# A change to a kernel

A Trainium2 kernel in raw Bass. Each change is traced through the code before it is run; then its result is given, and at the end why.

## The inputs

From the reference program:

~~~python
D_MODEL = 1024
BATCH = 1
SEQ = 256
DEPTH = 2
HEAD_DIM = 64
N_HEADS_A = 8
N_HEADS_B = 8
MOBA_BLOCK = 256
MOBA_TOPK = 3
MOBA_QCHUNK = 32
DILATED_PAIRS = ((128, 1), (512, 4), (2048, 16))
BAND_BLOCK = 128
ROPE_THETA = 10000.0
GDN_QK_HEADS = 8
GDN_V_HEADS = 16
GDN_HEAD_DIM = 128
GDN_CONV = 4
GDN_CHUNK = 64
N_EXPERTS = 32
N_GROUPS = 4
EXPERTS_PER_GROUP = N_EXPERTS // N_GROUPS
TOP_K = 2
D_FF_EXPERT = 512
MOE_BLOCK = 256
LN_EPS = 1e-5
NORM_EPS = 1e-6
NEG = -1e30
N_EVEN = (DEPTH + 1) // 2
N_ODD = DEPTH // 2
AB_HEADS = N_HEADS_A + N_HEADS_B
AB_IN = 3 * AB_HEADS * HEAD_DIM
AB_OUT = AB_HEADS * HEAD_DIM
GDN_QK = GDN_QK_HEADS * GDN_HEAD_DIM
GDN_V = GDN_V_HEADS * GDN_HEAD_DIM
GDN_CONV_CH = 2 * GDN_QK + GDN_V
GDN_IN = GDN_CONV_CH + GDN_V + 2 * GDN_V_HEADS
DEEPNORM_ALPHA = (2.0 * DEPTH) ** 0.25
DEEPNORM_BETA = (8.0 * DEPTH) ** -0.25
kernel_name = "moba_dilated_gdn_grouped_moe_deepnorm"
f32 = jnp.float32
_drawn_inputs = setup_inputs
def setup_inputs(seed: int = 0) -> dict:
    key = jax.random.key(seed)
    ks = jax.random.split(key, 20)
    def nrm(k, shape, scale):
        return jax.random.normal(k, shape, f32) * scale
    beta = DEEPNORM_BETA
    dt = jnp.exp(jax.random.uniform(ks[6], (N_ODD, GDN_V_HEADS), f32, math.log(1e-3), math.log(1e-1)))
    return {
        "x": nrm(ks[0], (BATCH, SEQ, D_MODEL), 1.0),
        "ab_w_in": nrm(ks[1], (N_EVEN, D_MODEL, AB_IN), D_MODEL ** -0.5),
        "ab_w_out": nrm(ks[2], (N_EVEN, AB_OUT, D_MODEL), beta * AB_OUT ** -0.5),
        "gdn_w_in": nrm(ks[3], (N_ODD, D_MODEL, GDN_IN), D_MODEL ** -0.5),
        "gdn_conv_w": nrm(ks[4], (N_ODD, GDN_CONV, GDN_CONV_CH), GDN_CONV ** -0.5),
        "gdn_a_log": jnp.log(jax.random.uniform(ks[5], (N_ODD, GDN_V_HEADS), f32, 1.0, 16.0)),
        "gdn_dt_bias": dt + jnp.log(-jnp.expm1(-dt)),
        "gdn_norm_g": 1.0 + nrm(ks[7], (N_ODD, GDN_HEAD_DIM), 0.02),
        "gdn_w_out": nrm(ks[8], (N_ODD, GDN_V, D_MODEL), beta * GDN_V ** -0.5),
        "mix_ln_g": 1.0 + nrm(ks[9], (DEPTH, D_MODEL), 0.02),
        "mix_ln_b": nrm(ks[10], (DEPTH, D_MODEL), 0.02),
        "router_w": nrm(ks[11], (D_MODEL, N_EXPERTS), D_MODEL ** -0.5),
        "router_bias": nrm(ks[12], (N_EXPERTS,), 0.01),
        "moe_w1": nrm(ks[13], (DEPTH, N_EXPERTS, D_MODEL, D_FF_EXPERT), D_MODEL ** -0.5),
        "moe_w3": nrm(ks[14], (DEPTH, N_EXPERTS, D_MODEL, D_FF_EXPERT), D_MODEL ** -0.5),
        "moe_w2": nrm(ks[15], (DEPTH, N_EXPERTS, D_FF_EXPERT, D_MODEL), beta * D_FF_EXPERT ** -0.5),
        "ffn_ln_g": 1.0 + nrm(ks[16], (DEPTH, D_MODEL), 0.02),
        "ffn_ln_b": nrm(ks[17], (DEPTH, D_MODEL), 0.02),
    }
def setup_inputs(seed=0):
    import zlib
    import numpy as np
    out = dict(_drawn_inputs(seed))
    spreads = {}
    factors = {'gdn_norm_g': 8.0}
    for name, (base, spread) in spreads.items():
        noise = np.random.default_rng([zlib.crc32(name.encode()), seed]).standard_normal(out[name].shape)
        drawn = base * np.exp(spread * noise) if base else spread * noise
        out[name] = __import__('jax').numpy.asarray(drawn.astype(out[name].dtype))
    for name, factor in factors.items():
        out[name] = (out[name] * factor).astype(out[name].dtype)
    return out
~~~

## The kernel

This version passes the check below. Parts that the changes do not touch are left out, as marked.

~~~python
from contextlib import ExitStack
import numpy as np
import concourse.bass as bass
from concourse import mybir
F32 = mybir.dt.float32
BF16 = mybir.dt.bfloat16
I32 = mybir.dt.int32
U32 = mybir.dt.uint32
U8 = mybir.dt.uint8
ALU = mybir.AluOpType
ACT = mybir.ActivationFunctionType
AX = mybir.AxisListType.X
P = 128
D = 1024
SEQ = 256
NT = SEQ // P
DJ = D // P
HALF = 512
# ... lines 19 to 21 left out
DH = 64
# ... lines 23 to 26 left out
C = 64
# ... lines 28 to 34 left out
ROW_BANKS = (2, 4)
LEVELS = 6
# ... lines 37 to 43 stand in the diff
QK_BANKS = (6, 3)
O_BANK = 7
# ... lines 46 to 53 left out
RING = 6
UNIT_ATT = 0
# ... lines 56 to 64 left out
N_CONST = _at
# ... lines 66 to 93 left out
class Own:
    def __init__(self, eng, sem):
        self.eng, self.sem, self.n, self.loop = eng, sem, 0, None
# ... lines 97 to 99 left out
    def wait(self):
        self.eng.wait_ge(self.sem, self.n if self.loop is None else self.loop + self.n)
    def link(self, ins):
        self(ins)
        self.wait()
def build(nc, a, out):
    with ExitStack() as ctx:
        def sb(name, shape, dt=F32):
            return ctx.enter_context(nc.sbuf_tensor(name, shape, dt))
        def sem(name):
            return ctx.enter_context(nc.semaphore(name))
        ring = sb("ring", [P, RING, DJ, HALF])
        x = sb("x", [P, NT, D])
        xT = sb("xT", [P, DJ, SEQ])
        y = sb("y", [P, NT, D])
        arena = sb("arena", [P, 72 * 256])
        const = sb("const", [P, N_CONST])
# ... lines 117 to 126 stand in the diff
        psum = [ctx.enter_context(nc.psum_tensor(f"bank{i}", [P, HALF], F32)) for i in range(8)]
        def k(name):
            at, w = COLS[name]
            return const[:, at:at + w]
        ident = k("ident")
        def area(kb, shape, dt=F32, size=4):
            n = int(np.prod(shape)) * size // 4
            at = int(kb * 256)
            v = arena[:, at:at + n]
            if dt != F32:
                v = v.bitcast(dt)
            if len(shape) == 1:
                return v
            names = "abcde"[:len(shape)]
            sizes = {n_: s for n_, s in zip(names[1:], shape[1:])}
            return v.rearrange(f"p ({' '.join(names)}) -> p {' '.join(names)}", **sizes)
# ... lines 143 to 152 left out
        row_sum = area(46.125, [4, NT])
        xs = area(0, [NT, 3, DJ, P], BF16, 2)
# ... lines 155 to 169 stand in the diff
            nonlocal route_at
            n = int(np.prod(shape)) // (2 if dt == BF16 else 1)
# ... lines 172 to 213 left out
        cw = sb("cw", [P, P])
        cw_in = area(58, [P])
        wba = area(58.5, [DJ, 48])
        ab = area(68, [8])
# ... lines 218 to 226 stand in the diff
        xT_ps, xT_sb = sem("xT_ps"), sem("xT_sb")
        y_sb, var_sb, rstd_sb = sem("y_sb"), sem("var_sb"), sem("rstd_sb")
        mix_ps = sem("mix_ps")
        proj_ps, rope_sb, v_sb, tr_ps, qkT_sb = (sem(n) for n in ("proj_ps", "rope_sb", "v_sb", "tr_ps", "qkT_sb"))
        s_ps, s_read, max_sb, exp_sb, p_sb = (sem(n) for n in ("s_ps", "s_read", "max_sb", "exp_sb", "p_sb"))
        pT_ps, pT_sb, o_ps, oT_sb = (sem(n) for n in ("pT_ps", "pT_sb", "o_ps", "oT_sb"))
        lgT_ps, lgT_sb, lg_ps, sc_sb, a_sb, rank_ps = (
            sem(n) for n in ("lgT_ps", "lgT_sb", "lg_ps", "sc_sb", "a_sb", "rank_ps"))
        part_act, left_sb, xs_sb, flag_sb = sem("part_act"), sem("left_sb"), sem("xs_sb"), sem("flag_sb")
        cw_ps, cw_sb = sem("cw_ps"), sem("cw_sb")
        ba_ps, ba_exp, ba_ab, ba_sp, gc_sb, col_ps, col_sb, col_exp = (
            sem(n) for n in ("ba_ps", "ba_exp", "ba_ab", "ba_sp", "gc_sb", "col_ps", "col_sb", "col_exp"))
        cv_ps, xc_sb, cv_sb, ce_sb, si_sb, sq_sb, ss_ps, qk_sb, vt_ps, vt_sb = (
            sem(n) for n in ("cv_ps", "xc_sb", "cv_sb", "ce_sb", "si_sb", "sq_sb", "ss_ps", "qk_sb", "vt_ps", "vt_sb"))
        row_ps, dm_sb, dt_sb, kk_ps, att_sb = (sem(n) for n in ("row_ps", "dm_sb", "dt_sb", "kk_ps", "att_sb"))
        ly_ps, ly_sb, tl_ps, tri_sb, tt_ps, tt_sb = (
            sem(n) for n in ("ly_ps", "ly_sb", "tl_ps", "tri_sb", "tt_ps", "tt_sb"))
# ... lines 244 to 273 left out
        fast = [Moe(fast_sems), Moe(fast_sems, 1, NE)]
        more = [Moe(moe_sems("more0")), Moe(moe_sems("more1"))]
        more_full = [[sem(f"more{layer}_full{i}") for i in range(RING)] for layer in range(2)]
        block = ctx.enter_context(nc.Block())
        def rows(w, cols):
            return w[:, cols].rearrange("(p j) n -> p j n", j=DJ)
        def tiles(w, cols):
            return w[:, cols].rearrange("(c p) n -> p c n", p=P)
        def expert_parts(layer, e):
            w1 = a["moe_w1"][layer, bass.ds(e, 1)].rearrange("a (p j) f -> (a p) j f", j=DJ)
            w3 = a["moe_w3"][layer, bass.ds(e, 1)].rearrange("a (p j) f -> (a p) j f", j=DJ)
            w2 = a["moe_w2"][layer, bass.ds(e, 1)].rearrange("a (h p c) n -> (a p) h (c n)", h=2, c=2)
# ... lines 286 to 289 left out
        def _(sp):
# ... lines 291 to 304 left out
            def load(u, src):
                if u >= RING:
                    sp.wait_ge(*consumed(u - RING))
                sp.dma_start(ring[:, u % RING], src).then_inc(slot_full[u % RING], 16)
            def part(m, slot):
                dst = ring[:, slot]
                return dst.rearrange("p (h q) n -> p h (q n)", h=2) if m == 2 else dst
            def load_experts(layer, u0):
# ... lines 313 to 318 left out
                with sp.Fori(1, NE // 2) as i:
                    for b in range(2):
                        for m, src in enumerate(expert_parts(layer, i * 2 + b)):
                            u = u0 + 3 * b + m
                            sp.wait_ge((s.w1_used, s.h_ps, s.y_ps)[m], i * 2 + (b - 1 + s.e))
                            sp.dma_start(part(m, u % RING), src).then_inc(slot_full[u % RING], 16)
            def load_more(layer):
                s = more[layer]
                sp.wait_ge(flag_sb, layer + 1)
                over = sp.value_load(flag[0:1, layer, 0:1])
                with sp.If(over > CAP):
                    sp.wait_ge(fast[layer].y_ps, NE + fast[layer].e)
                    for n in range(2):
                        for m, src in enumerate(expert_parts(layer, n)):
                            sp.dma_start(part(m, 3 * n + m), src).then_inc(more_full[layer][3 * n + m], 16)
                    with sp.Fori(1, (NIT - NE) // 2) as i:
                        for b in range(2):
                            e = (i * 2 + b) % NE
                            for m, src in enumerate(expert_parts(layer, e)):
                                sp.wait_ge((s.w1_used, s.h_ps, s.y_ps)[m], i * 2 + (b - 1 + s.e))
                                sp.dma_start(part(m, 3 * b + m), src).then_inc(more_full[layer][3 * b + m], 16)
                    sp.wait_ge(s.y_ps, NIT - NE)
# ... lines 341 to 352 stand in the diff
            load_more(0)
            for u in range(12):
                load(UNIT_GDN + u, rows(a["gdn_w_in"][0], slice(u * HALF, (u + 1) * HALF)))
# ... lines 356 to 361 left out
            for t in range(NT):
                sp.wait_ge(x_ready, 7 + t)
                sp.dma_start(out[0, t * P:(t + 1) * P, :], x[:, t]).then_inc(out_done, 16)
            sp.wait_ge(out_done, 16 * NT)
        @block.gpsimd
        def _(pool):
            def load_ln(n, g, b):
                pool.dma_start(lnp[:, 0], g.partition_broadcast(P)).then_inc(ln_in, 16)
                pool.dma_start(lnp[:, 1], b.partition_broadcast(P)).then_inc(ln_in, 16)
            def parts(layer):
                for t in range(NT):
                    pool.wait_ge(part_act, 4 * layer + t + 1)
                    nc.gpsimd.tensor_tensor(out=res[:, t].rearrange("p (j q) -> p j q", j=DJ),
                                            in0=x[:, t].rearrange("p (q j) -> p j q", j=DJ), in1=xs[:, t, 0],
                                            op=ALU.subtract).then_inc(left_sb, 1)
                for t in range(NT):
# ... lines 378 to 386 stand in the diff
            pool.dma_start(rbias[:], a["router_bias"].partition_broadcast(P)).then_inc(small_in, 16)
            pool.dma_start(norm_g[:], a["gdn_norm_g"][0].partition_broadcast(P)).then_inc(small_in, 16)
            pool.wait_ge(x_ready, 2)
            load_ln(1, a["ffn_ln_g"][0], a["ffn_ln_b"][0])
# ... lines 391 to 397 stand in the diff
            pool.dma_start(ab[32:48, 0:1], a["gdn_dt_bias"].rearrange("o h -> h o")).then_inc(gdn_in, 16)
            pool.dma_start(ab[32:48, 1:2], a["gdn_a_log"].rearrange("o h -> h o")).then_inc(gdn_in, 16)
            pool.wait_ge(x_ready, 4)
            for n in range(2):
                nc.gpsimd.memset(xc[:, n, :, 0:TAPS - 1], 0.0).then_inc(init, 1)
            pool.wait_ge(ident_in, 16)
            pool.wait_ge(col_ps, 1)
            pool.wait_ge(cw_ps, 1)
            for h in range(GH):
                if h == 4:
                    pool.wait_ge(tr2_ps, 16)
                nc.gpsimd.tensor_copy(triT[:, h % 4], ident.unsqueeze(1).to_broadcast([P, NC_, P])).then_inc(init, 1)
# ... lines 410 to 412 left out
            load_ln(3, a["ffn_ln_g"][1], a["ffn_ln_b"][1])
            parts(1)
# ... lines 415 to 429 stand in the diff
                            last = transpose(psum[b][:, jj * SEQ + t * P:jj * SEQ + (t + 1) * P], x[:, t, j::DJ], ident)
# ... lines 431 to 437 stand in the diff
                qk = [n for n in range(6) if order[n][1] < 2]
# ... lines 439 to 446 stand in the diff
                                pe.wait_ge(v_sb, 2 * (n // 3 - 1) + t + 1)
# ... lines 448 to 453 stand in the diff
                        last.then_inc(proj_ps, 1)
                def transpose_qk(n, t):
# ... lines 456 to 462 left out
                def scores(h):
# ... lines 464 to 468 left out
                    part = slice(e * DH, (e + 1) * DH)
# ... lines 470 to 479 left out
                def values(h):
# ... lines 481 to 487 left out
                    col = slice(h * DH, (h + 1) * DH)
# ... lines 489 to 523 left out
                for t in range(NT):
                    for h in range(2):
                        output(t, h, range(PAIRS // 2, PAIRS)).then_inc(mix_ps, 1)
            def router(layer):
                pe.wait_ge(small_in, 64)
                transpose_x(1 + 2 * layer)
                for j in range(DJ):
                    pe.wait_ge(xT_sb, 4 * (1 + 2 * layer) + j // 2 + 1)
                    last = mm(psum[4][0:NE, 0:SEQ], rw[:, j], xT[:, j], start=(j == 0), stop=(j == DJ - 1))
                last.then_inc(lgT_ps, 1)
                pe.wait_ge(lgT_sb, layer + 1)
# ... lines 535 to 543 stand in the diff
                mm(r[:, NE:2 * NE], ones_b[:], both_b[:, 0], start=True, stop=False)
                mm(r[:, NE:2 * NE], upper_b[:], both_b[:, 1], start=False, stop=True)
                mm(r[:, 2 * NE:3 * NE], ones_b[:], both_b[:, 0], start=True, stop=False)
                mm(r[:, 2 * NE:3 * NE], ones_b[:], both_b[:, 1], start=False, stop=True).then_inc(rank_ps, 1)
            def gather(s, b, wait):
                pe.wait_ge(s.pick, wait + s.e)
                for j in range(DJ):
                    for t in range(NT):
                        for part in range(3):
                            mm(psum[4][:, j * CAP:(j + 1) * CAP], xs[:, t, part, j], pick[:, b, t],
                               start=(t == 0 and part == 0), stop=(t == NT - 1 and part == 2))
                for t in range(NT):
# ... lines 556 to 608 stand in the diff
                pe.wait_ge(flag_sb, layer + 1)
# ... lines 610 to 620 stand in the diff
                    if n >= 2:
                        pe.wait_ge(xc_sb, n - 1)
# ... lines 623 to 665 left out
                for n in range(18):
# ... lines 667 to 689 left out
                    if n == 4:
                        pe.wait_ge(gc_sb, 1)
                        for w in range(2):
                            src = gT[0:16, 2] if w else gcT[:]
# ... lines 694 to 700 left out
                for half in range(2):
# ... lines 702 to 773 left out
                    def finish(g):
# ... lines 775 to 782 left out
                        if c < NC_ - 1:
# ... lines 784 to 786 left out
                            for e in range(2):
                                part = slice(e * C, (e + 1) * C)
# ... lines 789 to 843 left out
        def _(act):
            do = nc.scalar.activation
            own = Own(act, own_act)
            def copy(o, i, **kw):
                return do(o, i, ACT.Copy, **kw)
# ... lines 849 to 858 left out
            def attention():
# ... lines 860 to 874 left out
                for s in range(TURNS):
# ... lines 876 to 888 left out
                    if m is not None:
# ... lines 890 to 892 left out
                        copy(pT[:, m % 2], psum[2][:, 0:384]).then_inc(pT_sb, 1)
                    m = head_at(s - 4)
                    if m is not None and m % 2:
                        act.wait_ge(o_ps, m + 1)
                        copy(oT[:, m // 2], psum[O_BANK][:, 0:SEQ]).then_inc(oT_sb, 1)
            def moe(layer):
                evacuate_xT(1 + 2 * layer)
                for t in range(NT):
                    act.wait_ge(x_ready, 4 * layer + 1 + t)
                    copy(xs[:, t, 0], x[:, t].rearrange("p (q j) -> p j q", j=DJ)).then_inc(part_act, 1)
                act.wait_ge(lgT_ps, layer + 1)
                copy(lgT[0:NE], psum[4][0:NE, 0:SEQ]).then_inc(lgT_sb, 1)
                act.wait_ge(lg_ps, layer + 1)
                do(scores.rearrange("p t e -> p (t e)"), psum[5][:, 0:NT * NE], ACT.Exp, scale=-1.0).then_inc(sc_sb, 1)
                for t in range(NT):
                    act.wait_ge(left_sb, 2 * layer + t + 1)
                    copy(xs[:, t, 1], res[:, t].rearrange("p (j q) -> p j q", j=DJ)).then_inc(part_act, 1)
# ... lines 910 to 920 stand in the diff
                with act.If(over > CAP):
                    experts(more[layer], NIT - NE)
                with act.Else():
                    act.nop()
            def gdn():
                evacuate_xT(2)
                def decays(half, n):
# ... lines 928 to 930 left out
                    do(sdec[:, h], rowv[:, :, :, C - 1], ACT.Exp).then_inc(dt_sb, 1)
                    do(ty[:, n], ty[:, n], ACT.Exp).then_inc(dt_sb, 1)
                    if n == 3:
                        dec = gcol[:, 5].rearrange("p (c h) -> p c h", h=GH)[:, :, 4 * half:4 * half + 4]
                        do(dec, dec, ACT.Exp).then_inc(dec_exp, 1)
                for n in range(18):
                    if 1 <= n <= 16:
# ... lines 938 to 940 left out
                        do(ce[:, (n - 1) % 2], cv[:, (n - 1) % 2], ACT.Tanh, scale=0.5).then_inc(ce_sb, 1)
                    if n < 16:
                        act.wait_ge(cv_ps, n + 1)
# ... lines 944 to 950 stand in the diff
                        act.wait_ge(cw_ps, 1)
                        copy(cw[:], psum[7][:, 0:P]).then_inc(cw_sb, 1)
                        act.wait_ge(ba_ps, 1)
                        do(gT[0:16, 4], psum[3][0:16, 0:SEQ], ACT.Exp, scale=-1.0).then_inc(ba_exp, 1)
                        do(ab[32:48, 2:3], ab[32:48, 1:2], ACT.Exp).then_inc(ba_exp, 1)
                        act.wait_ge(ba_ab, 1)
                        own.link(do(gT[32:48, 1], gT[32:48, 1], ACT.Exp))
                        do(gT[32:48, 1], gT[32:48, 1], ACT.Ln, bias=1.0).then_inc(ba_sp, 1)
                    if 2 <= n < 10:
# ... lines 960 to 963 left out
                        do(sq[:, m % 2], gq[:, m // 4, 2 * (m % 4):2 * (m % 4) + 2], ACT.Square).then_inc(sq_sb, 1)
                    if 4 <= n < 12 and n % 2 == 0:
# ... lines 966 to 968 left out
                        for i in range(2):
                            act.wait_ge(ss_ps, m + i + 1)
                            own(do(rn[:, i].rearrange("p a b -> p (a b)"), psum[2 + 2 * i][:], ACT.Ln, bias=eps[:],
                                   scale=0.25))
# ... lines 973 to 980 left out
                    if n >= 10:
                        h = n - 10
                        act.wait_ge(vt_ps, h + 1)
                        copy(vtok[:, :, h], psum[6 + h % 2][:].rearrange("p (c d) -> p c d", c=NC_),
                             scale=0.5).then_inc(vt_sb, 1)
# ... lines 986 to 1030 left out
                for i in range(10):
                    if i < 8:
# ... lines 1033 to 1035 left out
                        do(zt[:, i % 4], psum[Z_BANKS[i % 4]][:], ACT.Tanh, scale=0.5).then_inc(z_exp, 1)
                    if i >= 2:
# ... lines 1038 to 1040 left out
                        for hh in range(2):
                            dst = goT[:, 2 * (2 * zz + hh):2 * (2 * zz + hh) + 2, 2 * cp * C:2 * (cp + 1) * C]
                            ins = copy(dst.rearrange("p e (c i) -> p c e i", c=2),
                                       psum[2 + m % 2][:, 2 * hh * P:2 * (hh + 1) * P].rearrange(
                                           "p (c e i) -> p c e i", c=2, e=2))
                            if hh:
# ... lines 1047 to 1073 stand in the diff
                            own(ins)
                def scaled(t):
# ... lines 1076 to 1079 left out
                    own.link(v.tensor_scalar(out=w, in0=w, scalar1=-0.5, scalar2=1.5, op0=ALU.mult, op1=ALU.add))
                    own.link(v.tensor_tensor(out=r, in0=r, in1=w, op=ALU.mult))
                    v.scalar_tensor_tensor(out=x[:, t], in0=y[:, t], scalar=r, in1=lnp[:, 1], op0=ALU.mult,
# ... lines 1083 to 1090 stand in the diff
                                                         in1=psum[(0 if n else ATT_OUT) + 2 * h + t][:],
                                                         op0=ALU.mult, op1=ALU.add)
                            if h:
                                ins.then_inc(y_sb, 1)
                                dve.wait_ge(y_sb, 2 * n + t + 1)
                            else:
# ... lines 1097 to 1103 stand in the diff
                    if t == 0 and n % 2 == 0:
                        own.wait()
                        scaled(0)
                own.wait()
                for t in range(NT if n % 2 else 1):
                    scaled(t if n % 2 else 1)
            def attention():
                dve.wait_ge(const_in, 16)
                cos = k("cos").rearrange("p (t a h d) -> p t a h d", t=NT, a=1, h=1)
                sin = k("sin").rearrange("p (t a h d) -> p t a h d", t=NT, a=1, h=1)
                def rotate(i):
                    n, t = 3 * (i // 4) + i // 2 % 2, i % 2
                    dve.wait_ge(proj_ps, 2 * n + t + 1)
                    if i >= 2:
                        dve.wait_ge(tr_ps, i - 1)
                    src = psum[4 + t][:].rearrange("p (a d) -> p a d", d=32)
# ... lines 1120 to 1164 left out
            def route(layer):
                iota = k("iota")
# ... lines 1167 to 1212 left out
                own.wait()
                dve.wait_ge(rank_ps, layer + 1)
                own(v.tensor_reduce(out=cnt, in_=psum[6][:, 2 * NE:3 * NE], axis=AX, op=ALU.max))
                own.link(v.scalar_tensor_tensor(out=t32, in0=psum[6][:, 0:2 * NE].rearrange("p (t e) -> p t e", t=NT),
                                                scalar=1.0, in1=both, op0=ALU.add, op1=ALU.mult))
# ... lines 1218 to 1224 stand in the diff
                o2 = Own(dve, s.own)
                o2.n = s.o
                def picks(n, b):
# ... lines 1228 to 1239 stand in the diff
                dve.sem_inc(s.gpt, 1)
                picks(0, 0)
                dve.wait_ge(s.gathered, 1 + s.e)
# ... lines 1243 to 1249 stand in the diff
                        o2.n, o2.loop = n0 + per * b, i * (2 * per)
# ... lines 1251 to 1268 stand in the diff
                    turn(i, False)
                turn(steps // 2 - 1, True)
            def moe(layer):
                route(layer)
                experts(fast[layer], NE, 0)
                dve.wait_ge(flag_sb, layer + 1)
                over = dve.value_load(flag[0:1, layer, 0:1])
# ... lines 1276 to 1283 stand in the diff
                dve.wait_ge(gdn_in, 80)
                hi = slice(32, 48)
                own.link(v.tensor_scalar(out=gT[hi, 0], in0=psum[3][hi, 0:SEQ], scalar1=ab[hi, 0:1], scalar2=None,
                                         op0=ALU.add))
# ... lines 1288 to 1297 left out
                for c in range(NC_):
                    col = slice(c * C, (c + 1) * C)
# ... lines 1300 to 1303 left out
                def decays(half, n):
# ... lines 1305 to 1315 left out
                    for e in range(2):
                        part = slice(e * C, (e + 1) * C)
# ... lines 1318 to 1324 left out
                for n in range(18):
# ... lines 1326 to 1343 left out
                    if n < 16:
# ... lines 1345 to 1348 left out
                        for tap in range(TAPS):
                            for i in range(2):
                                ch = 2 * n + i
                                wt = cw[:, tap * 32 + ch:tap * 32 + ch + 1]
                                src = xc[:, b, i, tap:tap + SEQ]
# ... lines 1354 to 1374 left out
                    if n == 6:
# ... lines 1376 to 1379 left out
                        own.wait()
                for half in range(2):
                    if half:
                        dve.wait_ge(ao_sb, 16)
                    def decayed(n, w):
# ... lines 1385 to 1392 left out
                        own.wait()
                    for n in range(4):
                        h = 4 * half + n
# ... lines 1396 to 1402 stand in the diff
                    for n in range(4):
                        decayed(n, 0)
                        dve.sem_inc(att_sb, 1)
# ... lines 1406 to 1483 left out
def kernel(**inputs):
# ... lines 1485 to 1487 left out
    const, levels = tables()
# ... lines 1489 to 1496 left out
~~~

## The check

Each version is built for the chip and then run in the instruction-level simulator with its race detector on. The run must end, and the outputs must be finite and agree with the reference within bounds. A version can fail by a data race, a semaphore race, a deadlock, NaN or inf, wrong values, a read of memory that it has not written, or a refusal by the build. The simulator fills memory that was never written with NaN and refuses most reads of bytes that still belong to an earlier tile.

## Change 1, to the kernel above

~~~diff
--- before.py
+++ after.py
@@ -37,7 +37,10 @@
 NE = 32
 NG = 4
 EG = NE // NG
-CAP = 64
+CAP = 32
+TILES = P // CAP
+Q = D // TILES
+FH = HALF // TILES
 PASSES = SEQ // CAP
 NIT = PASSES * NE
 OWN_HEAD, OWN_STEP, OWN_LAST = 7, 7, 2
@@ -117,10 +120,9 @@
         levels = sb("levels", [P, LEVELS, P], U8)
         upper_b = sb("upper_b", [P, P], BF16)
         ones_b = sb("ones_b", [P, P], BF16)
-        zeros_b = sb("zeros_b", [P, P], BF16)
         rw = sb("rw", [P, DJ, NE])
         rbias = sb("rbias", [P, NE])
-        stats = sb("stats", [P, NT, 2, 6])
+        stats = sb("stats", [P, NT, TILES, 6])
         mv = sb("mv", [P, NT, 2])
         spread = sb("spread", [P, NT, 3])
         eps = sb("eps", [P, 1])
@@ -155,15 +157,15 @@
         res = area(60, [NT, D])
         xeT = area(16, [DJ, CAP])
         pick = area(18, [2, NT, CAP], BF16, 2)
-        gpick = area(19, [2, NT, 2, CAP])
+        gpick = area(19, [2, NT, TILES, CAP])
         gpT = area(21, [2, NT, P])
-        eh = area(23, [SEQ])
-        hg = area(24, [SEQ])
-        hm = area(25, [2, P])
-        hT = area(26, [2, 2, CAP])
-        y_e = area(27, [HALF])
+        eh = area(23, [FH])
+        hg = area(24, [FH])
+        hm = area(25, [FH])
+        hT = area(26, [TILES, CAP])
+        y_e = area(27, [Q])
         pos = area(29, [NT, NIT])
-        gate = area(30.25, [NT, NIT])
+        gate = area(12, [NT, NIT])
         lgT = area(32, [SEQ])
         route_at = 33 * 256
         def scratch(shape, dt=F32):
@@ -218,9 +220,11 @@
         norm_g = sb("norm_g", [P, GD])
         gcT = sb("gcT", [16, SEQ])
         flag = sb("flag", [P, 2, 2], I32)
-        ident_in, const_in, small_in, x_in, ln_in, gdn_in, out_done = (
-            sem(n) for n in ("ident_in", "const_in", "small_in", "x_in", "ln_in", "gdn_in", "out_done"))
+        ident_in, const_in, small_in, ln_in, gdn_in, out_done = (
+            sem(n) for n in ("ident_in", "const_in", "small_in", "ln_in", "gdn_in", "out_done"))
         slot_full = [sem(f"slot_full{i}") for i in range(RING)]
+        x_half = [sem(f"x_half{t}") for t in range(NT)]
+        first_in = [sem(f"first_in{i}") for i in range(2)]
         init = sem("init")
         own_act, own_dve = sem("own_act"), sem("own_dve")
         x_ready = sem("x_ready")
@@ -341,12 +345,17 @@
                 with sp.Else():
                     sp.nop()
             sp.dma_start(ident, a["const"][:, 0:P]).then_inc(ident_in, 16)
-            sp.dma_start(x[:], a["x"].rearrange("b (t p) d -> p (b t) d", p=P)).then_inc(x_in, 16)
+            for t in range(NT):
+                sp.dma_start(x[:, t], a["x"][0, t * P:(t + 1) * P, :]).then_inc(x_half[t], 16)
+            src = rows(a["ab_w_in"][0], slice(0, HALF))
+            for i in range(2):
+                sp.dma_start(ring[:, 0, 4 * i:4 * i + 4], src[:, 4 * i:4 * i + 4]).then_inc(first_in[i], 16)
+            sp.dma_start(const[:, P:], a["const"][:, P:]).then_inc(const_in, 16)
             for g in range(2):
                 for w in range(3):
-                    if g == 0 and w == 1:
-                        sp.dma_start(const[:, P:], a["const"][:, P:]).then_inc(const_in, 16)
-                    load(UNIT_ATT + 3 * g + w, rows(a["ab_w_in"][0], slice(w * D + g * HALF, w * D + (g + 1) * HALF)))
+                    if g or w:
+                        load(UNIT_ATT + 3 * g + w,
+                             rows(a["ab_w_in"][0], slice(w * D + g * HALF, w * D + (g + 1) * HALF)))
             for h in range(2):
                 load(UNIT_ATT + 6 + h, tiles(a["ab_w_out"][0], slice(h * HALF, (h + 1) * HALF)))
             load_experts(0, UNIT_MOE0)
@@ -378,9 +387,9 @@
                     pool.wait_ge(part_act, 4 * layer + 2 + t + 1)
                     nc.gpsimd.tensor_tensor(out=xs[:, t, 2], in0=res[:, t].rearrange("p (j q) -> p j q", j=DJ),
                                             in1=xs[:, t, 1], op=ALU.subtract).then_inc(xs_sb, 1)
-            nc.gpsimd.memset(zeros_b[:], 0.0).then_inc(init, 1)
             nc.gpsimd.memset(flag[:], 0).then_inc(init, 1)
             nc.gpsimd.memset(eps[:], NORM_EPS).then_inc(init, 1)
+            pool.wait_ge(proj_ps, 1)
             load_ln(0, a["mix_ln_g"][0], a["mix_ln_b"][0])
             pool.dma_start(levels_in, a["levels"].rearrange("p (n q) -> p n q", n=LEVELS)).then_inc(small_in, 16)
             pool.dma_start(rw[:], a["router_w"].rearrange("(p j) e -> p j e", j=DJ)).then_inc(small_in, 16)
@@ -391,7 +400,7 @@
             parts(0)
             pool.dma_start(cw_in, a["gdn_conv_w"][0].rearrange("w (c p) -> (w c) p", p=P)).then_inc(gdn_in, 16)
             nc.gpsimd.memset(wba, 0.0).then_inc(init, 1)
-            pool.wait_ge(init, 4)
+            pool.wait_ge(init, 3)
             for i, at in enumerate((0, 32)):
                 src = a["gdn_w_in"][0][:, QKV_CH + 2048 + 16 * i:QKV_CH + 2048 + 16 * (i + 1)]
                 pool.dma_start(wba[:, :, at:at + 16], src.rearrange("(p j) n -> p j n", j=DJ)).then_inc(gdn_in, 16)
@@ -415,15 +424,16 @@
         @block.tensor
         def _(pe):
             mm, transpose = nc.tensor.matmul, nc.tensor.transpose
-            zeros_row = zeros_b[:].unsqueeze(1).to_broadcast([P, 4, P])
             def slot_ready(u):
-                pe.wait_ge(slot_full[u % RING], 16 * (u // RING + 1))
+                pe.wait_ge(slot_full[u % RING], 16 * (u // RING + (1 if u % RING else 0)))
             def transpose_x(n):
                 for t in range(NT):
                     if n:
                         pe.wait_ge(x_ready, 2 * (n - 1) + 1 + t)
                         pe.wait_ge(mix_ps, 4 * n)
                         pe.wait_ge(y_sb, 2 * n)
+                    else:
+                        pe.wait_ge(x_half[t], 16)
                     for b in range(4):
                         for jj in range(2):
                             j = 2 * b + jj
@@ -431,7 +441,6 @@
                         if t:
                             last.then_inc(xT_ps, 1)
             def attention():
-                pe.wait_ge(x_in, 16)
                 pe.wait_ge(ident_in, 16)
                 transpose_x(0)
                 order = [(0, 0), (0, 1), (0, 2), (1, 0), (1, 1), (1, 2)]
@@ -439,8 +448,8 @@
                 def project(n, t, js=range(DJ)):
                     u = UNIT_ATT + n
                     if js[0] == 0:
-                        slot_ready(u)
                         if n:
+                            slot_ready(u)
                             if order[n - 1][1] < 2:
                                 pe.wait_ge(rope_sb, 2 * qk.index(n - 1) + t + 1)
                             else:
@@ -448,6 +457,7 @@
                     for j in js:
                         if n == 0:
                             pe.wait_ge(xT_sb, j // 2 + 1)
+                            pe.wait_ge(first_in[j // 4], 16)
                         last = mm(psum[4 + t][:], xT[:, j, t * P:(t + 1) * P], ring[:, u % RING, j],
                                   start=(j == 0), stop=(j == DJ - 1))
                     if js[-1] == DJ - 1:
@@ -535,9 +545,8 @@
                 for t in range(NT):
                     last = transpose(psum[5][:, t * NE:(t + 1) * NE], lgT[0:NE, t * P:(t + 1) * P], ident[0:NE, 0:NE])
                 last.then_inc(lg_ps, 1)
-                for t in range(NT):
-                    for h in range(2):
-                        mm(psum[2 * h + t][:], k("alpha"), x[:, t, h * HALF:(h + 1) * HALF], start=True, stop=False)
+                for h in range(TILES):
+                    mm(psum[h][:], k("alpha"), x[:, :, h * Q:(h + 1) * Q], start=True, stop=False)
                 pe.wait_ge(a_sb, layer + 1)
                 r = psum[6]
                 mm(r[:, 0:NE], upper_b[:], both_b[:, 0], start=True, stop=True)
@@ -556,53 +565,51 @@
                     last = transpose(psum[5][:, t * P:(t + 1) * P],
                                      gpick[:, b, t].rearrange("p d s -> p (d s)"), ident)
                 last.then_inc(s.gathered, 1)
-            def scatter(s, b, wait):
+            def scatter(s, b, wait, stop=False):
                 pe.wait_ge(s.y, wait + s.g)
                 pe.wait_ge(s.gpt, wait + s.g)
                 for t in range(NT):
-                    for h in range(2):
+                    for h in range(TILES):
                         part = slice(h * CAP, (h + 1) * CAP)
-                        last = mm(psum[2 * h + t][:], gpT[part, b, t], y_e[part], start=False, stop=False,
-                                  skip_group_check=True)
+                        last = mm(psum[h][:, t * Q:(t + 1) * Q], gpT[part, b, t], y_e[part], start=False, stop=stop and t == NT - 1,
+                                  skip_group_check=not (stop and t == NT - 1), tile_position=(h * CAP, 0))
                 return last
             def experts(s, fulls, steps, first):
                 def turn(i, ends):
                     for b in range(2):
                         n = i * 2 + b
                         slots = [(first + 3 * b + m) % RING for m in range(3)]
-                        filled = [i * 16 + 16 * ((first + 3 * b + m) // RING + 1) for m in range(3)]
+                        filled = [i * 16 + 16 * ((first + 3 * b + m) // RING + (1 if slots[m] or fulls is not slot_full else 0))
+                                  for m in range(3)]
                         pe.wait_ge(s.xe, n + (1 + s.e))
                         pe.wait_ge(s.gpt, n + (2 + s.g))
                         for m in range(2):
                             pe.wait_ge(fulls[slots[m]], filled[m])
                             for j in range(DJ):
-                                for h in range(2):
-                                    last = mm(psum[5][h * CAP:(h + 1) * CAP, m * SEQ:(m + 1) * SEQ], xeT[:, j],
-                                              ring[:, slots[m], j, h * SEQ:(h + 1) * SEQ],
-                                              start=(j == 0), stop=(j == DJ - 1))
+                                for h in range(TILES):
+                                    last = mm(psum[5][h * CAP:(h + 1) * CAP, m * FH:(m + 1) * FH], xeT[:, j],
+                                              ring[:, slots[m], j, h // 2 * SEQ + h % 2:(h // 2 + 1) * SEQ:2],
+                                              start=(j == 0), stop=(j == DJ - 1), tile_position=(0, h * CAP))
                             last.then_inc((s.w1_used, s.h_ps)[m], 1)
                         scatter(s, 1 - b, n + 1)
                         pe.wait_ge(s.hm, n + (1 + s.e))
-                        for c in range(2):
-                            last = transpose(psum[6][:, c * P:(c + 1) * P], hm[:, c], ident)
-                        last.then_inc(s.hT_ps, 1)
+                        transpose(psum[6][:, 0:P], hm, ident).then_inc(s.hT_ps, 1)
                         if not (ends and b):
                             gather(s, 1 - b, n + 2)
                         pe.wait_ge(s.hT, n + (1 + s.e))
                         pe.wait_ge(fulls[slots[2]], filled[2])
                         w2 = w2_view(slots[2])
-                        for g in range(2):
-                            for c in range(2):
-                                for h in range(2):
-                                    last = mm(psum[7][h * CAP:(h + 1) * CAP], hT[:, c, g],
-                                              w2[:, g, c, h * HALF:(h + 1) * HALF],
-                                              start=(g == 0 and c == 0), stop=(g == 1 and c == 1))
+                        for g in range(TILES):
+                            for h in range(TILES):
+                                last = mm(psum[7][h * CAP:(h + 1) * CAP, 0:Q], hT[:, g],
+                                          w2[:, g // 2, g % 2, h * Q:(h + 1) * Q],
+                                          start=(g == 0), stop=(g == TILES - 1), tile_position=(0, h * CAP))
                         last.then_inc(s.y_ps, 1)
                 gather(s, 0, 1)
                 with pe.Fori(0, steps // 2 - 1) as i:
                     turn(i, False)
                 turn(steps // 2 - 1, True)
-                scatter(s, 1, steps + 1).then_inc(s.scattered, 1)
+                scatter(s, 1, steps + 1, True).then_inc(s.scattered, 1)
             def moe(layer, u0):
                 router(layer)
                 pe.wait_ge(xs_sb, 2 * (layer + 1))
@@ -610,11 +617,13 @@
                 experts(fast[layer], slot_full, NE, u0)
                 over = pe.value_load(flag[0:1, layer, 0:1])
                 with pe.If(over > CAP):
+                    pe.wait_ge(more[layer].y, 1)
+                    for h in range(TILES):
+                        mm(psum[h][:], ident, y[:, :, h * Q:(h + 1) * Q], start=True, stop=False)
                     experts(more[layer], more_full[layer], NIT - NE, 0)
                 with pe.Else():
                     pe.nop()
-                for b in (0, 2, 1, 3):
-                    mm(psum[b][:], zeros_b[:], zeros_row, start=False, stop=True).then_inc(mix_ps, 1)
+                pe.sem_inc(mix_ps, 4)
             def gdn():
                 transpose_x(2)
                 def project(n):
@@ -910,11 +919,12 @@
                 def experts(s, steps):
                     with act.Fori(0, steps) as n:
                         act.wait_ge(s.gathered, n + (1 + s.e))
-                        copy(xeT.rearrange("p j s -> p (j s)"), psum[4][:]).then_inc(s.xe, 1)
+                        copy(xeT.rearrange("p j s -> p (j s)"), psum[4][:, 0:DJ * CAP]).then_inc(s.xe, 1)
                         act.wait_ge(s.h_ps, n + (1 + s.e))
-                        do(eh, psum[5][:, 0:SEQ], ACT.Tanh, scale=0.5).then_inc(s.sig, 1)
+                        do(eh, psum[5][:, 0:FH], ACT.Tanh, scale=0.5).then_inc(s.sig, 1)
                         act.wait_ge(s.hT_ps, n + (1 + s.e))
-                        copy(hT.rearrange("p c g s -> p (c g s)"), psum[6][:, 0:SEQ]).then_inc(s.hT, 1)
+                        copy(hT.rearrange("p g s -> p (g s)"), psum[6][:, 0:P]).then_inc(s.hT, 1)
+                nc.scalar.preload_act_table_set("exp_and_others")
                 act.wait_ge(flag_sb, layer + 1)
                 experts(fast[layer], NE)
                 over = act.value_load(flag[0:1, layer, 0:1])
@@ -944,7 +954,7 @@
                         if n >= 2:
                             act.wait_ge(cv_sb, n - 1)
                         else:
-                            act.wait_ge(init, 6)
+                            act.wait_ge(init, 5)
                         copy(xc[:, n % 2, :, TAPS - 1:], psum[n % 2][:].rearrange("p (i t) -> p i t", i=2)
                              ).then_inc(xc_sb, 1)
                     if n == 0:
@@ -1047,27 +1057,35 @@
                                 ins.then_inc(gt_sb, 1)
                             else:
                                 own(ins)
+            def table(name):
+                nc.scalar.preload_act_table_set(name)
             attention()
+            table("natural_log_exp_and_others")
             inverse_root(0)
             moe(0)
+            table("natural_log_exp_and_others")
             inverse_root(1)
             gdn()
+            table("natural_log_exp_and_others")
             inverse_root(2)
             moe(1)
+            table("natural_log_exp_and_others")
             inverse_root(3)
         @block.vector
         def _(dve):
             v = nc.vector
             own = Own(dve, own_dve)
             def layer_norm(n):
+                pieces = TILES if n % 2 else 2
+                w_ = D // pieces
                 def summed(t, h):
-                    return psum[2 * h + t][:] if n % 2 else y[:, t, h * HALF:(h + 1) * HALF]
+                    return psum[h][:, t * Q:(t + 1) * Q] if n % 2 else y[:, t, h * HALF:(h + 1) * HALF]
                 def gained(t):
-                    for h in range(2):
-                        col = slice(h * HALF, (h + 1) * HALF)
+                    for h in range(pieces):
+                        col = slice(h * w_, (h + 1) * w_)
                         ins = v.scalar_tensor_tensor(out=y[:, t, col], in0=summed(t, h), scalar=mv[:, t, 0:1],
                                                      in1=lnp[:, 0, col], op0=ALU.subtract, op1=ALU.mult)
-                        if n % 2 and h:
+                        if n % 2 and h == pieces - 1:
                             ins.then_inc(y_sb, 1)
                             dve.wait_ge(y_sb, 2 * n + t + 1)
                         else:
@@ -1083,8 +1101,9 @@
                                            op1=ALU.add).then_inc(x_ready, 1)
                 dve.wait_ge(ln_in, 32 * (n + 1))
                 for t in range(NT):
-                    for h in range(2):
-                        dve.wait_ge(mix_ps, 4 * n + (4 if n % 2 else 2 * t + h + 1))
+                    for h in range(pieces):
+                        if n % 2 == 0:
+                            dve.wait_ge(mix_ps, 4 * n + 2 * t + h + 1)
                         col = slice(h * HALF, (h + 1) * HALF)
                         if n % 2 == 0:
                             ins = v.scalar_tensor_tensor(out=y[:, t, col], in0=x[:, t, col], scalar=ALPHA,
@@ -1097,7 +1116,7 @@
                                 own.link(ins)
                         own(v.bn_stats(stats[:, t, h], summed(t, h)))
                     own.wait()
-                    own.link(v.bn_aggr(mv[:, t], stats[:, t]))
+                    own.link(v.bn_aggr(mv[:, t], stats[:, t, 0:pieces]))
                     v.tensor_scalar(out=spread[:, t, 0:1], in0=mv[:, t, 1:2], scalar1=LN_EPS, scalar2=None,
                                     op0=ALU.add).then_inc(var_sb, 1)
                     gained(t)
@@ -1218,7 +1237,7 @@
                 for q in range(PASSES):
                     own(v.tensor_scalar(out=pos[:, :, q * NE:(q + 1) * NE], in0=t32, scalar1=-1.0 - q * CAP,
                                         scalar2=None, op0=ALU.add))
-                dve.wait_ge(init, 2)
+                dve.wait_ge(init, 1)
                 v.tensor_copy(flag[:, layer, 0:1], cnt).then_inc(flag_sb, 1)
                 own.wait()
             def experts(s, steps, base):
@@ -1228,12 +1247,17 @@
                     for t in range(NT):
                         at = pos[:, t, bass.ds(n + base, 1)]
                         o2(v.tensor_scalar(out=pick[:, b, t], in0=k("iota"), scalar1=at, scalar2=None, op0=ALU.is_equal))
-                        ins = v.tensor_scalar(out=gpick[:, b, t], in0=k("iota").unsqueeze(1).to_broadcast([P, 2, CAP]),
+                        ins = v.tensor_scalar(out=gpick[:, b, t],
+                                              in0=k("iota").unsqueeze(1).to_broadcast([P, TILES, CAP]),
                                               scalar1=at, scalar2=gate[:, t, bass.ds(n + base, 1)],
                                               op0=ALU.is_equal, op1=ALU.mult)
                         o2(ins)
                     o2.wait()
                     dve.sem_inc(s.pick, 1)
+                if base:
+                    for h in range(TILES):
+                        o2(v.tensor_copy(y[:, :, h * Q:(h + 1) * Q], psum[h][:].rearrange("p (t q) -> p t q", t=NT)))
+                    o2.wait()
                 o2(v.memset(y_e, 0.0))
                 o2.link(v.memset(gpT[:, 1], 0.0))
                 dve.sem_inc(s.y, 1)
@@ -1243,7 +1267,7 @@
                 o2.link(v.tensor_copy(gpT[:, 0].rearrange("p t q -> p (t q)"), psum[5][:, 0:SEQ]))
                 dve.sem_inc(s.gpt, 1)
                 n0, per = o2.n, OWN_STEP
-                assert n0 == s.o + OWN_HEAD
+                assert n0 == s.o + OWN_HEAD + (TILES if base else 0)
                 def turn(i, ends):
                     for b in range(2):
                         n = i * 2 + b
@@ -1251,18 +1275,16 @@
                         if not (ends and b):
                             picks(n + 1, 1 - b)
                         dve.wait_ge(s.sig, n + (1 + s.e))
-                        o2.link(v.scalar_tensor_tensor(out=hg, in0=eh, scalar=1.0, in1=psum[5][:, 0:SEQ], op0=ALU.add,
+                        o2.link(v.scalar_tensor_tensor(out=hg, in0=eh, scalar=1.0, in1=psum[5][:, 0:FH], op0=ALU.add,
                                                        op1=ALU.mult))
-                        v.scalar_tensor_tensor(out=hm.rearrange("p c q -> p q c"),
-                                               in0=hg.rearrange("p (q c) -> p q c", c=2), scalar=0.5,
-                                               in1=psum[5][:, SEQ:2 * SEQ].rearrange("p (q c) -> p q c", c=2),
+                        v.scalar_tensor_tensor(out=hm, in0=hg, scalar=0.5, in1=psum[5][:, FH:2 * FH],
                                                op0=ALU.mult, op1=ALU.mult).then_inc(s.hm, 1)
                         if not (ends and b):
                             dve.wait_ge(s.gathered, n + (2 + s.e))
                             o2.link(v.tensor_copy(gpT[:, 1 - b].rearrange("p t q -> p (t q)"), psum[5][:, 0:SEQ]))
                             dve.sem_inc(s.gpt, 1)
                         dve.wait_ge(s.y_ps, n + (1 + s.e))
-                        o2.link(v.tensor_copy(y_e, psum[7][:]))
+                        o2.link(v.tensor_copy(y_e, psum[7][:, 0:Q]))
                         dve.sem_inc(s.y, 1)
                         assert o2.n == n0 + per * b + (OWN_LAST if ends and b else per)
                 with dve.Fori(0, steps // 2 - 1) as i:
@@ -1276,8 +1298,9 @@
                 with dve.If(over > CAP):
                     dve.wait_ge(fast[layer].scattered, 1 + fast[layer].runs)
                     experts(more[layer], NIT - NE, NE)
+                    dve.wait_ge(more[layer].scattered, 1)
                 with dve.Else():
-                    dve.nop()
+                    dve.wait_ge(fast[layer].scattered, 1 + fast[layer].runs)
                 layer_norm(1 + 2 * layer)
             def gdn():
                 dve.wait_ge(ba_ps, 1)
@@ -1396,7 +1419,7 @@
                         dve.wait_ge(dt_sb, 2 * h + 2)
                         dve.wait_ge(kk_ps, h + 1)
                         decayed(n, 1)
-                        dve.wait_ge(init, 7 + h)
+                        dve.wait_ge(init, 6 + h)
                         v.copy_predicated(triT[:, n], levels[:, 0].unsqueeze(1).to_broadcast([P, NC_, P]),
                                           nlt[:, n]).then_inc(tri_init, 1)
                     dve.wait_ge(vt_ps, 8)
~~~

### Trace

1. Hunks in order.
- CAP 64 to 32, adding TILES=4, Q=256, FH=128. PASSES becomes 8 and NIT 256.
- `zeros_b` goes. `stats` widens to four pieces.
- Arena views resized, with `gate` moved from 30.25 to 12.
- `x_in` is replaced by `x_half[t]` and `first_in[i]`.
- SP splits the loads of x and unit 0; the const load comes earlier.
- Pool drops one `init` increment and gains `wait_ge(proj_ps, 1)`. The `init` thresholds fall by one.
- PE: `slot_ready`, `transpose_x`, `project`, alpha matmuls, scatter and experts in four tiles, an identity reload for overflow, `sem_inc(mix_ps, 4)`.
- ACT: narrower copies and table preloads.
- DVE: layer norm in four pieces, overflow copies into y, waits on `scattered`.

2. Arena bytes. `xs` is 2·3·8·128·2 = 12288 B, so 0 to 12 KiB; `gate` is 2·256·4 = 2 KiB, so 12 to 14; `xeT` 16 to 17; `pick` 256 B at 18; `gpick` 2·2·4·32·4 = 2 KiB, 19 to 21; `gpT` 21 to 23; `eh`, `hg`, `hm`, `hT` 0.5 KiB each at 23, 24, 25, 26; `y_e` 27 to 28; `pos` 29 to 31; `lgT` 32 to 33. No printed MoE views overlap. Other phases' tenants of 12 to 14 are left out. `gate` is written in `route`, after the attention or GDN output has been normalised on the same DVE, and last read by `picks` before `layer_norm(1 + 2 * layer)`. The next phase starts from that norm's `x_ready`.

3. Does slot 0 count correctly? Unit 0 no longer raises `slot_full[0]`; unit 6 raises it to 16. `slot_ready(6)` waits 16·(1+0) = 16. Unit 7 in slot 1 waits 32, and slot 1 received units 1 and 7. In experts, slot 0 uses the same shift plus 16 per `i`, one fill per slot per turn pair; the `more_full` semaphores had every fill counted and keep the +1. `project(0, t)` skips `slot_ready` and waits `first_in[j // 4]`, so j=0..3 read the first half and j=4..7 the second. The counts agree.

4. x: t=0 transposes wait `x_half[0]`, t=1 wait `x_half[1]`. The DVE's first read of x follows `mix_ps`, which follows both. The early pool wait `proj_ps >= 1` needs only x, ident, ring unit 0 and ACT evacuation, none of which needs Pool's later DMAs. No cycle.

5. `init`: flag 1, eps 2, wba 3, xc 4 and 5, triT 6+h. Waits: DVE 1, Pool 3, ACT 5, DVE `6 + h`. All match. Whether an unseen line waits on `init` cannot be told.

6. Gather: outputs `psum[4][:, j*32:(j+1)*32]`, 256 columns, and ACT reads `0:DJ * CAP` = 256 into `xeT` [8,32]. Each j group finishes before the next start. The `gpick` transposes have 4·32 = 128 rows into bank 5 columns 0..255, which h also uses now. The gather follows `wait_ge(s.hm, ...)`, after ACT's tanh and DVE's multiplies. The next h matmuls wait `s.gpt, n + 2`, raised after the DVE copy.

7. h matmuls: lhsT `xeT[:, j]` is [128,32], output partitions 32h, 128 columns. For h=0 the columns are 0,2,..254; h=1: 1,3,..255; h=3: 257,..511. So f = (h//2)·256 + 2q + h%2. Does a start of one h clear another's bits? The PSUM page of the Trainium skill gives the zero region as bank × written quadrants; each h owns one quadrant, and m=1 starts after m=0 is complete. Closed.

8. `hm` is [128,128]; its transpose has q on partitions and h·32+s in columns, so `hT[:, g]` is [128,32]. The w2 load `(h p c) n` puts f = 256h + 2p + c, and `w2[:, g // 2, g % 2, ...]` selects f = 256(g//2)+2q+g%2. It matches step 7. `psum[7][32h.., 0:256]` gets columns h·256..; `y_e` takes `0:Q`.

9. Scatter: K=32 rows at 32h with `tile_position=(h * CAP, 0)`, output `psum[h][:, t*256:(t+1)*256]`. Could row tiles collide? The same page forbids different row tiles in one bank at once; here row tile h always uses bank h. Banks 0..3 were opened by `mm(psum[h][:], k("alpha"), x[:, :, h * Q:(h + 1) * Q], start=True...)`, 2·256 = 512 columns, so bits are set and accumulation adds.

10. Closing the group: only the last scatter has stop, at t=1, columns 256..511, while the start covered 512. Is the t=0 half left open? The stop flag has no hardware effect by that page, and the zero region is the whole bank, so a bank-level tracker closes on that matmul. An extent-level tracker could object; no printed line decides it. The remaining t=0 matmuls keep `skip_group_check`.

11. Fast trips. n=0: scatter of buffer 1 adds zeros from the memsets, y=1, gpt=2 after `gpT[:, 0]`. n=15: waits y 16, gpt 17. n=31: the gather is skipped, then `scatter(s, 1, 33, True)` waits y=33 and gpt=33: y is 1+32, gpt is 1+1+31 = 33. Closed. For DVE, the head is 2 memsets, 4 picks, 1 copy = 7, as asserted.

12. Overflow path. DVE waits `fast.scattered`, copies four banks to y, `o2.wait()`, then raises `more.y` to 1. PE waits that and reloads the banks with `ident` and `y[:, :, h*Q:...]`, start True. Own count rises by four, covered by `(TILES if base else 0)`. 224 steps give 112 pairs; loads cover i=1..111 with `% NE`. Then DVE waits `more.scattered` before rewriting y. PE cannot wait on `picks` first, since the gather comes after the reload and `picks` needs no PE result. No deadlock.

13. Layer norm: odd n reads `psum[h][:, t * Q:(t + 1) * Q]` after either branch's `scattered` wait, which is on the final matmul; the tensor-engine page says matmuls complete in order. Stats for four pieces of 256 go to `stats[:, t, 0:4]`; even n uses 0:2. The last of the four `gained` pieces raises `y_sb`. PE reuses banks after `y_sb, 2 * n`.

14. `pe.sem_inc(mix_ps, 4)` fires possibly before the scatter ends. Which waits rely on it? Among them PE's `mix_ps, 4 * n`, beside `y_sb`, and DVE's even norm n = 2, which needs later matmul increments from 9 up. Printed odd-norm readers no longer use it. Not a fault.

15. ACT: the preloads name sets containing Tanh, and Ln with Exp. They sit in order on ACT's own queue. `k("iota")` must be CAP wide for `to_broadcast([P, TILES, CAP])`; its table entry is left out.

16. Space: `stats` gains 96 B and `zeros_b` frees 256 B; three more semaphores. Small.

17. Weighing: no fault was met on the printed lines. The riskiest new access is the four-row-tile scatter and the read of banks 0..3 straight after it, closed by bank h per row tile and by `wait_ge(fast[layer].scattered, ...)`. Residual risk is the group-stop check, the unseen iota width and unseen `init` waits. A pass is forecast.

Verdict before the run: it passes the check (chance of passing: 77 in 100).

### Result

The version passed the check. It also gave the right result on a Trainium2 chip.

## Why change 1 passed

A near version failed with a data race:

~~~text
RaceCondition: Single-core race (core 0)
READ(ring) without proper synchronization with prior op WRITE(ring) that updates first_in0 to 16, but this READ only waited on first_in0 >= 0. The prior op is SDMA packets on HWDGE queue of SP (qSPDynamicHW) engines 0,1,2,3,4,5,6,7,8,9,10,11,12,13,14,15 (#3 on engine 0).
Prior Instruction I-55 :  SP DMACopy out=[dt.float32@ring_set:[[24576, 128], [512, 4], [1, 512]]] in=[dt.float32@in_ab_w_in_set:[[24576, 128], [3072, 4], [1, 512]]] queue=qSPDynamicHW mode=Copy oob_is_err=True cce_op=AluOpType.bypass single_packet=False ant_dge_precooked=True  update:S[first_in0]+=16
[cut]
~~~

From that version to this one:

~~~diff
--- before.py
+++ after.py
@@ -449,6 +449,6 @@
                     u = UNIT_ATT + n
                     if js[0] == 0:
-                        slot_ready(u)
                         if n:
+                            slot_ready(u)
                             if order[n - 1][1] < 2:
                                 pe.wait_ge(rope_sb, 2 * qk.index(n - 1) + t + 1)
@@ -458,4 +458,5 @@
                         if n == 0:
                             pe.wait_ge(xT_sb, j // 2 + 1)
+                            pe.wait_ge(first_in[j // 4], 16)
                         last = mm(psum[4 + t][:], xT[:, j, t * P:(t + 1) * P], ring[:, u % RING, j],
                                   start=(j == 0), stop=(j == DJ - 1))
@@ -571,6 +572,6 @@
                     for h in range(TILES):
                         part = slice(h * CAP, (h + 1) * CAP)
-                        last = mm(psum[h][:, t * Q:(t + 1) * Q], gpT[part, b, t], y_e[part], start=False, stop=stop,
-                                  skip_group_check=not stop, tile_position=(h * CAP, 0))
+                        last = mm(psum[h][:, t * Q:(t + 1) * Q], gpT[part, b, t], y_e[part], start=False, stop=stop and t == NT - 1,
+                                  skip_group_check=not (stop and t == NT - 1), tile_position=(h * CAP, 0))
                 return last
             def experts(s, fulls, steps, first):
~~~

The easiest place to break was the first projection. Unit 0 no longer arrives through `load`, so nothing raises `slot_full[0]` for it: its two halves raise `first_in[0]` and `first_in[1]` by 16 each. The new `slot_ready` waits for `16 * (u // RING + (1 if u % RING else 0))`, which is 0 for u = 0, so it holds nothing back.

What keeps the version right is `pe.wait_ge(first_in[j // 4], 16)` inside `project`: j = 0 to 3 wait for the first half, j = 4 to 7 for the second. For later units `slot_ready(u)` still counts: 16 for unit 6, whose slot 0 has had one counted fill, and 32 for unit 7, whose slot 1 has had two.

The near version called `slot_ready(u)` for n = 0 as well and lacked the `first_in` wait. Its message names a WRITE to `ring` by an SP DMA of four 512-wide pieces that raises `first_in0` to 16, and a READ that waited only for `first_in0 >= 0`. The reader is not named; it is likely the first `mm` of `project(0, 0)`. The rule comes from the message, and the Trainium skill's DMA page agrees: only the full 16 shows that all data has landed.

The trace in hindsight. The forecast was right. Step 3 decided it: it saw that unit 0 skips `slot_ready`, split the halves as j = 0..3 and j = 4..7, and recounted 16 for unit 6 and 32 for unit 7. One statement in step 1 is false, without effect on the forecast: the const load does not come earlier, since it was issued after unit 0 and before unit 1 in the old code and still is. Step 2 rested on left-out lines for other tenants of 12 to 14 KiB, step 5 for unseen `init` waits, and step 15 for the width of `iota`. Step 10 left open whether the group closing on the last matmul is accepted. The pass settles these for the check, and the chip run also gave the right result.

To carry over. When a load is split and moved to its own semaphores, check that every first reader of each piece waits for the full 16 on that piece's semaphore, or for work that follows such a wait, and recompute the old slot counter for the unit that no longer raises it, since its wait may fall to 0, and for the later units of that slot.
